# A change to a kernel

A Trainium2 kernel in raw Bass. Each change is traced through the code before it is run; then its result is given, and at the end why.

## The inputs

From the reference program:

~~~python
D_MODEL = 1024
BATCH = 1
SEQ = 128
DEPTH = 2
DEC_BATCH = 1
DEC_SEQ = 512
PAST_LEN = 128
GRID_W = 64
POOL_WINDOWS = (2, 4, 8, 16)
POOL_GROUP = 128
POOL_WIDTH = POOL_GROUP * len(POOL_WINDOWS)
N_HEADS = 8
QK_NOPE = 64
QK_ROPE = 32
QK_HEAD = QK_NOPE + QK_ROPE
V_HEAD = 64
Q_RANK = 384
KV_RANK = 256
ATTN_WIDTH = N_HEADS * V_HEAD
MIX_WIDTH = POOL_WIDTH + ATTN_WIDTH
IN_WIDTH = POOL_WIDTH + Q_RANK + KV_RANK + QK_ROPE
N_EXPERTS = 16
N_GROUPS = 4
EXPERTS_PER_GROUP = N_EXPERTS // N_GROUPS
TOP_K = 2
D_EXPERT = 256
ROPE_BASE = 10000.0
EPS = 1e-6
Q_BLOCK = 128
kernel_name = 'hybrid_pool_mla_moe_diffusion_step'
_drawn_inputs = setup_inputs
def setup_inputs(seed: int = 0) -> dict:
    key = jax.random.key(seed)
    ks = jax.random.split(key, 32)
    def nrm(k, shape, s):
        return jax.random.normal(k, shape, jnp.float32) * s
    def gain(k, shape):
        return 1.0 + 0.05 * jax.random.normal(k, shape, jnp.float32)
    return {
        'x_prompt': nrm(ks[0], (BATCH, SEQ, D_MODEL), 1.0),
        'x_sample': nrm(ks[1], (DEC_BATCH, DEC_SEQ, D_MODEL), 1.0),
        'cache_ckv': nrm(ks[2], (DEC_BATCH, DEPTH, PAST_LEN, KV_RANK), 1.0),
        'cache_krope': nrm(ks[3], (DEC_BATCH, DEPTH, PAST_LEN, QK_ROPE), 1.0),
        'c': nrm(ks[4], (DEC_BATCH, D_MODEL), 1.0),
        'c_ctx': nrm(ks[5], (D_MODEL,), 1.0),
        'ada_w': nrm(ks[6], (DEPTH, D_MODEL, 6 * D_MODEL), 0.5 * D_MODEL ** -0.5),
        'ada_b': nrm(ks[7], (DEPTH, 6 * D_MODEL), 0.02),
        'norm1_g': gain(ks[8], (DEPTH, D_MODEL)),
        'norm2_g': gain(ks[9], (DEPTH, D_MODEL)),
        'w_in': nrm(ks[10], (DEPTH, D_MODEL, IN_WIDTH), D_MODEL ** -0.5),
        'pool_w': nrm(ks[11], (DEPTH, len(POOL_WINDOWS), POOL_GROUP, POOL_GROUP), POOL_GROUP ** -0.5),
        'pool_scale': gain(ks[12], (DEPTH, POOL_WIDTH)),
        'q_a_norm_g': gain(ks[13], (DEPTH, Q_RANK)),
        'w_uq': nrm(ks[14], (DEPTH, Q_RANK, N_HEADS * QK_HEAD), Q_RANK ** -0.5),
        'kv_a_norm_g': gain(ks[15], (DEPTH, KV_RANK)),
        'w_ukv': nrm(ks[16], (DEPTH, KV_RANK, N_HEADS * (QK_NOPE + V_HEAD)), KV_RANK ** -0.5),
        'q_norm_g': gain(ks[17], (DEPTH, QK_HEAD)),
        'k_norm_g': gain(ks[18], (DEPTH, QK_HEAD)),
        'w_out': nrm(ks[19], (DEPTH, MIX_WIDTH, D_MODEL), MIX_WIDTH ** -0.5),
        'router_w': nrm(ks[20], (D_MODEL, N_EXPERTS), D_MODEL ** -0.5),
        'router_b': nrm(ks[21], (N_EXPERTS,), 0.01),
        'w_gate': nrm(ks[22], (DEPTH, N_EXPERTS, D_MODEL, D_EXPERT), D_MODEL ** -0.5),
        'w_up': nrm(ks[23], (DEPTH, N_EXPERTS, D_MODEL, D_EXPERT), D_MODEL ** -0.5),
        'w_down': nrm(ks[24], (DEPTH, N_EXPERTS, D_EXPERT, D_MODEL), D_EXPERT ** -0.5),
    }
def setup_inputs(seed=0):
    import zlib
    import numpy as np
    out = dict(_drawn_inputs(seed))
    spreads = {}
    factors = {'cache_ckv': 2.916,
     'cache_krope': 5.507,
     'q_a_norm_g': 6.488,
     'q_norm_g': 8.0,
     'k_norm_g': 8.0}
    for name, (base, spread) in spreads.items():
        noise = np.random.default_rng([zlib.crc32(name.encode()), seed]).standard_normal(out[name].shape)
        drawn = base * np.exp(spread * noise) if base else spread * noise
        out[name] = jnp.asarray(drawn.astype(out[name].dtype))
    for name, factor in factors.items():
        out[name] = (out[name] * factor).astype(out[name].dtype)
    return out
~~~

## The kernel

This version passes the check below. Parts that the changes do not touch are left out, as marked.

~~~python
from contextlib import ExitStack
import numpy as np
import concourse.bass as bass
from concourse import mybir
F32 = mybir.dt.float32
F16 = mybir.dt.float16
I32 = mybir.dt.int32
U32 = mybir.dt.uint32
ALU = mybir.AluOpType
ACT = mybir.ActivationFunctionType
AX = mybir.AxisListType
P = 128
DEPTH = 2
D = 1024
DC = D // P
SEQ, DEC = 128, 512
NT = (SEQ + DEC) // P
NTOK = NT * P
# ... lines 19 to 23 left out
NOPE, ROPE, VH = 64, 32, 64
QH = NOPE + ROPE
QR, KVR = 384, 256
QC, KC = QR // P, KVR // P
INW = POOLW + QR + KVR + ROPE
NE, EG, GE = 16, 4, 4
DE = 256
# ... lines 31 to 37 left out
HALF = 512
CH = 64
NSTEP = 18
NSTEP_MIN = 2 * NTOK // P
NCHUNK = 2 * NSTEP
NSLOT = NSTEP * P
RING = 5
# ... lines 45 to 66 left out
def constants():
    cols, at = [], {}
    def put(name, a):
        full = np.zeros((P, a.shape[1]), np.float32)
        full[:a.shape[0]] = a
        at[name] = (sum(c.shape[1] for c in cols), a.shape[1])
        cols.append(full)
    put("ident", np.eye(P, dtype=np.float32))
    sel = np.zeros((P, 8), np.float32)
    for j in range(4):
# ... lines 77 to 82 stand in the diff
    col = np.tile(np.arange(GRID_W), rows).astype(np.float32)
    ang = np.concatenate([row[:, None] * inv, col[:, None] * inv], -1).astype(np.float32)
    for name, f in (("cos", np.cos), ("sin", np.sin)):
# ... lines 86 to 93 left out
    put("edge", np.tile(edge.reshape(1, -1), (P, 1)))
# ... lines 95 to 102 left out
    half("step", np.tile(np.arange(NSTEP)[None], (P, 1)))
    half("token", np.arange(NT)[None] * P + i[:, None])
    put("ones", np.ones((P, P), np.float32))
# ... lines 106 to 112 stand in the diff
def step_kernel(nc, x_prompt, x_sample, cache_ckv, cache_krope, c, c_ctx, ada_w, ada_b, norm1_g, norm2_g, w_in, pool_w,
# ... lines 114 to 116 left out
    with es:
        def sb(name, shape, dt=F32):
            return es.enter_context(nc.sbuf_tensor(name, shape, dt))
        def sem(name):
            return es.enter_context(nc.semaphore(name))
        x = sb("x", [P, NT, D])
        actT = sb("actT", [P, DC, NTOK])
        big = sb("big", [P, 39552])
# ... lines 125 to 135 left out
        off = sb("off", [P, 2, NE])
# ... lines 137 to 144 left out
        ss = sb("ss", [P, 2 * NT])
        rs = sb("rs", [P, 2 * NT])
# ... lines 147 to 159 left out
        def k_(name):
            a, n = const_at[name]
            return cst[:, a:a + n]
# ... lines 163 to 165 left out
        def view(t, lo, shape):
            n = int(np.prod(shape))
            v = t[:, lo:lo + n]
            if len(shape) == 2:
                return v.rearrange("p (a b) -> p a b", b=shape[1])
            if len(shape) == 3:
                return v.rearrange("p (a b c) -> p a b c", b=shape[1], c=shape[2])
            return v
        def at(lo, *shape):
            return view(big, lo, shape)
# ... lines 176 to 178 left out
        def layer_views(l):
# ... lines 180 to 189 left out
            vw.qT = at(0, H, NTOK)
            vw.kT = at(6144, H, NKT * P)
            vw.V = [at(22016 + H * VH * i, H * VH) for i in range(CTX)] + [at(5120, H * VH)]
# ... lines 193 to 199 stand in the diff
        ckvT = [at(29440 + 256 * i, KC, P) for i in range(2)]
# ... lines 201 to 205 left out
        ss2 = at(35328, 2 * NT)
# ... lines 207 to 216 left out
        flat = actT[:, :, :].rearrange("p a b -> p (a b)")
# ... lines 218 to 223 stand in the diff
        wd = [at(6144 * s + 4096, 2, D) for s in range(RING)]
        half_gu = flat[:, 0:4096]
        half_d = at(30720, 2 * D)
# ... lines 227 to 229 left out
        def slot_of(e):
            return (e + 1) % RING
        def loads_of(s, e):
            return fifths(e + (RING + 1 - s if s > 0 else 1)) * 48
        def loads_before(s, l):
            return 48 + l * 48 * sum(slot_of(e) == s for e in range(NE))
        rt = 28672
        sel_s = view(big, rt, (NT * EG, GE))
        sig = view(big, rt + 80, (NT * EG, GE))
        lgt = view(big, rt + 2750, (NT, NE))
# ... lines 240 to 249 left out
        pick = view(big, rt + 1570, (2, NT))
        least = view(big, rt + 160, (NE, NTOK // CH))
# ... lines 252 to 258 left out
        n_more_s = big[:, 35680:35681].bitcast(I32)
        eslot = big[:, 35690:35690 + NCHUNK].bitcast(I32)
        is_ctx = big[:, 35740:35740 + NSTEP]
        is_ctx1 = big[:, 35760:35761]
        slot_p = big[:, rt + 2690:rt + 2695].bitcast(F16)
# ... lines 264 to 269 stand in the diff
        xg = xn[0]
# ... lines 271 to 275 left out
        bank = [es.enter_context(nc.psum_tensor(f"bank{i}", [P, HALF], F32)) for i in range(4, 8)]
        pair = [es.enter_context(nc.psum_tensor(f"pair{i}", [P, 2 * HALF], F32)) for i in range(2)]
        tb4, tb5, o6, a7 = bank
        kv_bank = [o6, a7]
# ... lines 280 to 285 stand in the diff
        y_rows = nc.dram_tensor("y_rows", [NSLOT, D], F32, kind="Internal").ap()
        mod_rows = nc.dram_tensor("mod_rows", [len(GROUPS), 2, 2 * D], F32, kind="Internal").ap()
# ... lines 288 to 297 left out
        ld_w = [sem(f"ld_w{s}") for s in range(RING)]
        y_fill = sem("y_fill")
        out_done = sem("out_done")
        c_in = [sem(f"c_in{t}") for t in range(NT)]
        cond_t, cond_s, start_d = sem("cond_t"), sem("cond_s"), sem("start_d")
        per_layer = {}
        def lsem(name, count):
            per_layer[name] = (sem(name), count)
            return per_layer[name][0]
        dv, pl = sem("dve_chain"), sem("pool_chain")
        x_sq, x_rs, h_ready = lsem("x_sq", 3 * NT), lsem("x_rs", 2 * NT), lsem("h_ready", 2 * NT)
# ... lines 309 to 315 stand in the diff
        h_st = [lsem("h_st0", 48), lsem("h_st1", 32)]
        in_mm, in_act, in_dve = (lsem(n, NT + NG) for n in ("in_mm", "in_act", "in_dve"))
        low_sq, low_r = (lsem(n, NT) for n in ("low_sq", "low_r"))
        q_mm, q_sq, q_ss, q_rs, q_n, q_rd = (lsem(n, NT) for n in ("q_mm", "q_sq", "q_ss", "q_rs", "q_n", "q_rd"))
        kv_mm, k_sq, k_ss, k_rs, v_cp, k_n, k_rd, krr_s = (lsem(n, NT + 1) for n in (
            "kv_mm", "k_sq", "k_ss", "k_rs", "v_cp", "k_n", "k_rd", "krr_s"))
        keep_s, keep_out, pool_z = lsem("keep_s", 1), lsem("keep_out", 16), lsem("pool_z", 1)
        pool_d, pool_mm, pool_ea, pool_ed = (lsem(n, NG) for n in ("pool_d", "pool_mm", "pool_ea", "pool_ed"))
        s_sc, s_mx, s_exp, s_nm, s_pt, s_pta, s_ptb = (lsem(n, NU) for n in (
            "s_sc", "s_mx", "s_exp", "s_nm", "s_pt", "s_pta", "s_ptb"))
        cx_sc, cx_mx, cx_exp, cx_nm, cx_pt, cx_ptc = (lsem(n, 2) for n in (
            "cx_sc", "cx_mx", "cx_exp", "cx_nm", "cx_pt", "cx_ptc"))
        s_pv, s_oc = lsem("s_pv", 1 + NGRP), lsem("s_oc", 1 + NGRP // 2)
        op_mm, op_g, op_x = (lsem(n, 2 * NT) for n in ("op_mm", "op_g", "op_x"))
        r_mask, r_tot, r_pe1, r_idx, r_slot, r_fin, y_done = (lsem(n, 1) for n in (
# ... lines 331 to 336 left out
        def passed(s, l):
            return next((n for t, n in per_layer.values() if t is s), 0) * l
        ctx_of = lambda t: 0 if t == 0 else 1
# ... lines 340 to 344 left out
        def _(sp):
# ... lines 346 to 358 left out
            def load_layer(l, expert_done):
# ... lines 360 to 375 left out
                expert_done(12)
# ... lines 377 to 382 stand in the diff
            sp.dma_start(crow[0:8], c_ctx.rearrange("(k p) -> k p", p=P)).then_inc(ld_cond, 16)
# ... lines 384 to 401 left out
            for l in range(DEPTH):
# ... lines 403 to 445 left out
                sp.dma_start(vw.gain, norm2_g[l].rearrange("(a n) -> a n", a=1).broadcast_to([P, D])).then_inc(ld_sg, 16)
                b_t, b_ta, b_td, b_sil, b_act, b_at, b_atc, b_sel, b_yd, gate_mm, up_mm, dn_mm, b_st, *w_s = by_layer[l]
                def load_expert(e):
                    s = slot_of(e)
                    sp.dma_start(wgu[s][:, :, 0:DE], w_gate[l, e].rearrange("(k p) n -> p k n", p=P)).then_inc(ld_w[s], 16)
                    sp.dma_start(wgu[s][:, :, DE:2 * DE], w_up[l, e].rearrange("(k p) n -> p k n", p=P)).then_inc(ld_w[s], 16)
                    sp.dma_start(wd[s][:, :, :], w_down[l, e].rearrange("(k p) n -> p k n", p=P)).then_inc(ld_w[s], 16)
                def expert_done(e):
                    steps = sp.value_load(fin[0:1, e:e + 1], min_val=1, max_val=NSTEP)
                    sp.wait_ge(dn_mm, steps)
# ... lines 456 to 466 stand in the diff
                sp.wait_ge(r_slot, L(r_slot) + 1)
# ... lines 468 to 470 left out
                sp.wait_ge(r_fin, L(r_fin) + 1)
# ... lines 472 to 477 left out
            for t in range(NT):
                sp.wait_ge(c_x, done + t + 1)
                dst = y_prompt[0] if t == 0 else y_sample[0, (t - 1) * P:t * P, :]
# ... lines 481 to 483 left out
        def _(pe):
# ... lines 485 to 519 left out
            def stay_awake(dst, n):
                for _ in range(n):
                    mm(dst[:, :], ident, cst[:, 0:HALF], start=True, stop=True, skip_group_check=True)
# ... lines 523 to 526 left out
            for l in range(DEPTH):
# ... lines 528 to 755 left out
                pe.wait_ge(s_oc, L(s_oc) + 1 + NGRP // 2)
# ... lines 757 to 763 stand in the diff
                        pe.wait_ge(xt_d, L(xt_d) + NT - 1)
                    elif j >= 2:
                        if j % 2 == 0:
                            pe.wait_ge(xt_a, L(xt_a) + j // 2)
                        else:
                            pe.wait_ge(xt_d, L(xt_d) + (j - 1) // 2)
                    for k in range(4):
# ... lines 771 to 788 stand in the diff
                else:
                    pe.wait_ge(ada_ev, len(GROUPS))
                pe.wait_ge(ld_route, 32)
                for k in range(DC):
# ... lines 793 to 825 stand in the diff
                mm(pos[:, 0:NT, :], k16("upto"), mask16[:, :, :], start=True, stop=False, skip_group_check=True)
                for i in range(NT):
                    after = NT - i
                    m = mm(pos[:, i + 1:i + 1 + after, :], k16("ones16"),
# ... lines 830 to 842 stand in the diff
                    for k in ks:
                        m = tr(pair[0][:, k * P:(k + 1) * P], xg[:, k * P:(k + 1) * P], ident)
                    return m
                def step(n, last):
                    first = pe.value_load(ech[0:1, bass.ds(n * 2, 1)], min_val=0, max_val=NE - 1)
                    place = pe.value_load(eslot[0:1, bass.ds(n * 2, 1)], min_val=0, max_val=RING - 1)
                    w_a, w_d = w_s
# ... lines 850 to 883 left out
                    pe.wait_ge(w_a, n * 3 + 3)
                    pe.wait_ge(w_d, n * 3 + 3)
                    for j in range(2):
                        for k in range(2):
                            if j == 0:
                                pe.wait_ge(b_atc, n * 2 + (k + 1))
                            for h in range(2):
                                m = mm(pair[1][CH * h:CH * h + CH, j * HALF:(j + 1) * HALF], acT[:, k, CH * h:CH * h + CH],
                                       weights(h, 4096 + k * D + j * HALF, HALF), start=(k == 0), stop=(k == 1),
                                       tile_position=(0, CH * h), skip_group_check=True)
# ... lines 894 to 903 stand in the diff
        @block.scalar
        def _(act):
# ... lines 906 to 909 left out
            f(condT[:, :, 0:2], a7[:, 0:16].rearrange("p (c k) -> p k c", k=DC), ACT.Silu).then_inc(cond_s, 1)
# ... lines 911 to 920 left out
            for l in range(DEPTH):
# ... lines 922 to 1065 left out
                    if NU <= un < NU + 2:
                        pool_evac(un - NU)
# ... lines 1068 to 1080 stand in the diff
                        .then_inc(x_sq, 1)
                def store_h2(t):
                    act.wait_ge(h_ready, L(h_ready) + NT + t + 1)
                    act.dma_start(h2_rows[t * P:(t + 1) * P, :], xn[t % 2]).then_inc(h_st[t % 2], 16)
                def sig_exp(n, a, b):
# ... lines 1086 to 1104 stand in the diff
                    act.wait_ge(b_t, n)
                    f(xgT[:, 0:4, :], pair[0][:, 0:HALF].rearrange("p (k n) -> p k n", n=P), ACT.Copy).then_inc(b_ta, 1)
                w_a = w_s[0]
                def half_weights(n):
                    second = act.value_load(ech[0:1, bass.ds(n * 2 + 1, 1)], min_val=0, max_val=NE - 1)
                    place = act.value_load(eslot[0:1, bass.ds(n * 2 + 1, 1)], min_val=0, max_val=RING - 1)
                    slot = wring[:, bass.ds(place, 1), :].rearrange("p a n -> p (a n)")
                    mine = slice(0, 4)
                    def gu(part):
                        pieces = lambda q: q.rearrange("p (k c n) -> p k c n", c=2, n=DE)[:, mine, part, :]
                        return f(pieces(half_gu), pieces(slot[:, 0:4096]), ACT.Copy)
                    for s in range(RING):
                        act.wait_ge(ld_w[s], loads_of(s, second) + loads_before(s, l))
                    return gu, lambda: f(half_d[:, 0 * D:0 * D + D], slot[:, 4096 + 0 * D:4096 + 0 * D + D], ACT.Copy)
                def step(n, last):
                    act.wait_ge(gate_mm, n + 1)
                    f(sil, tb4[:, 0:DE], ACT.Silu).then_inc(b_sil, 1)
                    for k in range(2):
                        act.wait_ge(b_at, n * 2 + (k + 1))
                        f(acT[:, k, :], (o6, a7)[k][:, 0:P], ACT.Copy).then_inc(b_atc, 1)
                    if not last:
                        rows_copy(n + 2)
                        gu, down = half_weights(n + 1)
                        gu(0).then_inc(w_a, 1)
                        gu(1).then_inc(w_a, 1)
                    act.wait_ge(dn_mm, n + 1)
                    if not last:
                        down().then_inc(w_a, 1)
# ... lines 1133 to 1149 stand in the diff
                act.wait_ge(b_st, n_more * 16 + 32)
                act.sem_inc(y_done, 1)
        @block.gpsimd
        def _(pool):
            tt, ts = nc.gpsimd.tensor_tensor, nc.gpsimd.tensor_scalar
# ... lines 1155 to 1157 left out
            for l in range(DEPTH):
                vw = lay[l]
                def link(ins):
# ... lines 1161 to 1168 stand in the diff
                    pool.wait_ge(low_sq, L(low_sq) + t + 1)
                    ts(low_ss[:, t, 0:1], low_ss[:, t, 0:1], 1.0 / QR, EPS, ALU.mult, ALU.add)
                    link(ts(low_ss[:, t, 1:2], low_ss[:, t, 1:2], 1.0 / KVR, EPS, ALU.mult, ALU.add))
                    tt(low_rs[:, t, :], low_ss[:, t, :], mhalf[:, 0:2], ALU.pow).then_inc(low_r, 1)
                def rope_key(j):
# ... lines 1174 to 1178 left out
                    if not 1 <= kt <= NT - 1:
                        tt(krr[:, kt, :], kr[:, kt, :], gk[:, NOPE:QH], ALU.mult).then_inc(krr_s, 1)
# ... lines 1181 to 1198 left out
                def pool_group(g):
                    if g == G_ORDER[0]:
                        pool.wait_ge(pool_z, L(pool_z) + 1)
                    src, bufs = vw.u[:, g, :], (vw.pa, vw.pb)
# ... lines 1203 to 1210 left out
                    for first, n in ((CTX0, SEQ), (LAT0, DEC)):
                        link(tt(w[:, first:first + 8], w[:, first:first + 8], e[:, 0:8], ALU.mult))
                        link(tt(w[:, first + n - 8:first + n], w[:, first + n - 8:first + n], e[:, 8:16], ALU.mult))
                    link(ts(w[:, GAP:PW - GAP], w[:, GAP:PW - GAP], 1.0 / WINDOWS[g], 0.0, ALU.mult, ALU.add))
# ... lines 1215 to 1221 stand in the diff
                        row_rs(3)
                        row_rs(4)
# ... lines 1224 to 1244 left out
                    if n >= 0:
# ... lines 1246 to 1248 left out
                            pool.wait_ge(pool_d, L(pool_d) + n)
# ... lines 1250 to 1257 stand in the diff
                    row_rs2(t)
# ... lines 1259 to 1269 left out
                pool.wait_ge(r_fin, L(r_fin) + 1)
                n_steps = pool.value_load(fin[0:1, NE - 1:NE], min_val=NSTEP_MIN, max_val=NSTEP)
                for b in range(1, NSTEP):
                    if b < NSTEP_MIN:
                        gather(b)
                    else:
                        with pool.If(n_steps > b):
# ... lines 1277 to 1282 stand in the diff
                            bass.IndirectOffsetOnAxis(ap=slot_i[:, w * NT + t:w * NT + t + 1], axis=0))\
                            .then_inc(c_in[t], 16)
        @block.vector
        def _(ve):
# ... lines 1287 to 1292 left out
            def link(ins):
                ins.then_inc(dv, 1)
                chain[0] += 1
                ve.wait_ge(dv, chain[0])
# ... lines 1297 to 1327 left out
            for l in range(DEPTH):
# ... lines 1329 to 1335 left out
                def norm2(t):
                    ve.wait_ge(x_rs, L(x_rs) + NT + t + 1)
                    if t >= 2:
                        ve.wait_ge(h_st[t % 2], L(h_st[t % 2]) + 16 * (t // 2))
                    c2 = ctx_of(t)
                    link(v.scalar_tensor_tensor(xn[t % 2], x[:, t, :], rs[:, NT + t:NT + t + 1], vw.G[:, c2, :], ALU.mult,
                                                ALU.mult))
                    v.tensor_tensor(xn[t % 2], xn[t % 2], vw.S[:, c2, :], ALU.add).then_inc(h_ready, 1)
# ... lines 1344 to 1346 left out
                def evac_h(t):
                    ve.wait_ge(t_mm, L(t_mm) + TURN_AT["h", t] + 1)
                    cols, src = slice(t * P, (t + 1) * P), tb5[:, :].rearrange("p (k n) -> p k n", n=P)
                    c2 = ctx_of(t)
                    for k in range(4):
                        m = v.tensor_scalar(actT[:, 4 + k, cols], src[:, k, :], gcol[:, 4 + k, c2:c2 + 1],
# ... lines 1353 to 1362 stand in the diff
                    ve.wait_ge(in_act, L(in_act) + t + 1)
# ... lines 1364 to 1367 left out
                    src, to = in_bank(t), cn[t % 2]
                    stt = v.scalar_tensor_tensor
# ... lines 1370 to 1573 left out
                for c2 in range(2):
                    v.scalar_tensor_tensor(vw.G[:, c2, :], vw.G[:, c2, :], 1.0, vw.gain, ALU.add, ALU.mult).then_inc(dv, 1)
                    chain[0] += 1
                ve.wait_ge(off_mm, L(off_mm) + 1)
                v.tensor_tensor(off2[:, :, :], a7[0:2, 0:NE].unsqueeze(1).broadcast_to([2, 2, NE]),
# ... lines 1579 to 1588 stand in the diff
                    b = val.unsqueeze(2).broadcast_to([P, q, n, n])
                    low_b = k_("lower").rearrange("p (i j) -> p i j", j=n).unsqueeze(1).broadcast_to([P, q, n, n])
# ... lines 1591 to 1595 left out
                def select(n, a, b):
                    qs = slice(a * EG, b * EG)
                    sg, se = sig[:, qs, :], sel_s[:, qs, :]
                    by_tile = lambda q: q.rearrange("p (t g) k -> p t (g k)", g=EG)
                    ve.wait_ge(r_e, L(r_e) + n)
                    link(ts(sg, sg, 1.0, None, ALU.add))
                    link(v.reciprocal(sg, sg))
                    link(tt(by_tile(se), by_tile(sg), rb[:, :].unsqueeze(1).broadcast_to([P, b - a, NE]), ALU.add))
                    ranks(rank[:, qs, :], se, cmp8[:, qs], GE)
                    link(stt(wsel[:, qs, :], rank[:, qs, :], 2.0, se, ALU.is_lt, ALU.mult))
                    link(red(gsc[:, a:b, :].rearrange("p t g -> p (t g)"), wsel[:, qs, :], AX.X, ALU.add))
                    ranks(best[:, a:b, :], gsc[:, a:b, :], gcmp8[:, a:b], EG)
                    link(ts(best[:, a:b, :], best[:, a:b, :], 1.0, None, ALU.is_lt))
                    return stt(mask16[:, a:b, :].rearrange("p t (g k) -> p (t g) k", k=GE), rank[:, qs, :], 2.0,
# ... lines 1610 to 1622 stand in the diff
                    xs = x[:, t, n * HALF:(n + 1) * HALF]
                    tt(xs, xs, vw.out_s[j % 2], ALU.add).then_inc(op_x, 1)
                    if j == 0:
# ... lines 1626 to 1652 stand in the diff
                link(red(nb, least, AX.X, ALU.add))
                link(v.tensor_tensor_scan(startx[:, 1:NE + 1], k_("ones")[:, 0:NE], nb, 0.0, ALU.mult, ALU.add))
# ... lines 1655 to 1688 left out
                def rows_copy(n):
                    ve.wait_ge(b_t, n)
                    v.tensor_copy(xgT[:, 4:8, :], pair[0][:, HALF:2 * HALF].rearrange("p (k n) -> p k n", n=P)).then_inc(b_td, 1)
                w_d = w_s[1]
                def half_weights(n):
                    second = ve.value_load(ech[0:1, bass.ds(n * 2 + 1, 1)], min_val=0, max_val=NE - 1)
                    place = ve.value_load(eslot[0:1, bass.ds(n * 2 + 1, 1)], min_val=0, max_val=RING - 1)
                    slot = wring[:, bass.ds(place, 1), :].rearrange("p a n -> p (a n)")
                    mine = slice(4, 8)
                    def gu(part):
                        pieces = lambda q: q.rearrange("p (k c n) -> p k c n", c=2, n=DE)[:, mine, part, :]
                        return v.tensor_copy(pieces(half_gu), pieces(slot[:, 0:4096]))
# ... lines 1701 to 1711 stand in the diff
                link(tt(gts, gts, bc(den, NE), ALU.mult))
# ... lines 1713 to 1719 left out
                    m = red(gates2[:, w * NT:(w + 1) * NT], prod[:, w], AX.X, ALU.add)
# ... lines 1721 to 1727 stand in the diff
                    ve.wait_ge(b_sil, n + 1)
# ... lines 1729 to 1732 left out
                    if not last:
                        rows_copy(n + 2)
                        gu, down = half_weights(n + 1)
                        gu(0).then_inc(w_d, 1)
                        gu(1).then_inc(w_d, 1)
# ... lines 1738 to 1755 left out
    table, at = constants()
# ... lines 1757 to 1769 left out
~~~

## The check

Each version is built for the chip and then run in the instruction-level simulator with its race detector on. The run must end, and the outputs must be finite and agree with the reference within bounds. A version can fail by a data race, a semaphore race, a deadlock, NaN or inf, wrong values, a read of memory that it has not written, or a refusal by the build. The simulator fills memory that was never written with NaN and refuses most reads of bytes that still belong to an earlier tile.

## Change 1, to the kernel above

~~~diff
--- before.py
+++ after.py
@@ -77,6 +77,10 @@
         for c in range(2):
             sel[32 * j + c, 2 * j + c] = 1
     put("sel", sel)
+    pick = np.zeros((P, 2 * NE), np.float32)
+    for p in range(P):
+        pick[p, p % (2 * NE)] = 1
+    put("pick", pick)
     rows = DEC // GRID_W
     inv = (np.float32(10000.0) ** (-np.arange(ROPE // 4, dtype=np.float32) / np.float32(ROPE // 4))).astype(np.float32)
     row = np.repeat(np.arange(rows), GRID_W).astype(np.float32)
@@ -106,7 +110,7 @@
     put("lower", np.tile((i[:4, None] > i[None, :4]).astype(np.float32).reshape(1, -1), (P, 1)))
     put("chunk", np.tile(np.arange(NCHUNK, dtype=np.float32)[None], (P, 1)))
     least = np.tile((np.arange(NTOK // CH) * CH).astype(np.float32), (NE, 1))
-    least[0, 0] = -1
+    least[0, 0:2] = -1
     put("least", np.tile(least.reshape(1, -1), (P, 1)))
     put("mhalf", np.full((P, 8), -0.5, np.float32))
     return np.concatenate(cols, 1), at
@@ -193,7 +197,7 @@
             vw.probT_c = at(20512, H, P)
             vw.S, vw.G, vw.gain = at(0, 2, D), at(2048, 2, D), at(4096, D)
             vw.out_s = [at(5120 + HALF * i, HALF) for i in range(2)]
-            vw.xT = [at(22016, 4, NTOK), at(18432, 4, NTOK)]
+            vw.xT = [at(22016 + D * i, DC, P) for i in range(2)]
             return vw
         lay = [layer_views(l) for l in range(DEPTH)]
         cqT = [at(28672 + 384 * i, QC, P) for i in range(2)]
@@ -218,6 +222,7 @@
         probT = [flat[:, 0:2 * NLK * 2 * P].rearrange("p (a k n) -> p a k n", a=2, n=2 * P),
                  big[:, 34688:34688 + 2 * NLK * 2 * P].rearrange("p (a k n) -> p a k n", a=2, n=2 * P)]
         rwg = at(37248, DC * 2, NE).rearrange("p (k c) e -> p k c e", c=2)
+        rw32 = at(37248, DC, 2 * NE)
         gate = at(37504, 2, D)
         wring = at(0, RING, 6144)
         wgu = [at(6144 * s, DC, 2 * DE) for s in range(RING)]
@@ -264,6 +269,7 @@
         slot_q = big[:, rt + 2700:rt + 2705].bitcast(F16)
         onep = big[:, rt + 2840:rt + 3480].bitcast(F16).rearrange("p (j n) -> p j n", n=P)
         oneb = big[:, rt + 3480:rt + 3480 + 2 * NT * NSTEP // 2].bitcast(F16).rearrange("p (j n) -> p j n", n=NSTEP)
+        part_l = [view(big, rt + 3700 + P * i, (P,)) for i in range(2)]
         slot_a = big[:, rt + 3610:rt + 3620].bitcast(U32)
         slot_b = big[:, rt + 3620:rt + 3630].bitcast(U32)
         prod = view(big, rt + 2520, (2, NT, NE))
@@ -280,6 +286,8 @@
         ctx_bank = [o6, tb5]
         def score_bank(un):
             return pair[(un + 1) % 2]
+        def logits(t):
+            return a7[:, 256 + t * NE:256 + (t + 1) * NE] if t < NT - 1 else o6[:, P:P + NE]
         def in_bank(s):
             return pair[1] if s == 1 else pair[0]
         h2_rows = nc.dram_tensor("h2_rows", [NTOK, D], F32, kind="Internal").ap()
@@ -309,7 +317,8 @@
         t_mm, t_a, t_d = (lsem(n, NTURN) for n in ("t_mm", "t_a", "t_d"))
         xt_mm, xt_a, xt_d = lsem("xt_mm", 2 * NT), lsem("xt_a", NT + 1), lsem("xt_d", NT)
         r_one, r_gate = lsem("r_one", 2), lsem("r_gate", 1)
-        r_mm, r_l, r_e = lsem("r_mm", 3), lsem("r_l", 2), lsem("r_e", 2)
+        r_pt, r_ps, r_mm, r_l, r_e = (lsem(n, c) for n, c in (
+            ("r_pt", NT), ("r_ps", NT), ("r_mm", NT), ("r_l", 2), ("r_e", 2)))
         col2_mm, col2_ev, rwg_s, off_mm, off_s = (lsem(n, c) for n, c in (
             ("col2_mm", 2), ("col2_ev", 2), ("rwg_s", 1), ("off_mm", 2), ("off_s", 2)))
         ld_gn2, ld_pw = sem("ld_gn2"), sem("ld_pw")
@@ -377,6 +386,8 @@
                 sp.dma_start(vw.wukv[:, :, :], w_ukv[l].rearrange("(k p) n -> p k n", p=P)).then_inc(ld_ukv, 16)
                 sp.dma_start(vw.wuq[:, :, :], w_uq[l].rearrange("(k p) n -> p k n", p=P)).then_inc(ld_uq, 16)
                 expert_done(13)
+                if l > 0:
+                    sp.wait_ge(c_in[NT - 1], l * 32)
                 sp.dma_start(vw.win_p[:, :, :], w_in[l, :, 0:POOLW].rearrange("(k p) n -> p k n", p=P)).then_inc(ld_winp, 16)
                 sp.dma_start(pscale[:, :], pool_scale[l].rearrange("(g p) -> p g", p=P),
                              allow_slow_non_contiguous=True).then_inc(ld_winp, 16)
@@ -456,11 +467,11 @@
                 load_expert(0)
                 sp.wait_ge(pool_d, L(pool_d) + NG)
                 sp.wait_ge(pool_mm, L(pool_mm) + NG)
-                sp.wait_ge(op_mm, L(op_mm) + NT)
+                sp.wait_ge(op_mm, L(op_mm) + 2 * NT - 1)
                 load_expert(1)
                 sp.wait_ge(op_g, L(op_g) + 2 * NT)
                 spread(gate, 3 * l + 2, D, ld_gate)
-                sp.wait_ge(r_mm, L(r_mm) + 3)
+                sp.wait_ge(r_pt, L(r_pt) + NT)
                 load_expert(2)
                 sp.wait_ge(op_x, L(op_x) + 2 * NT)
                 sp.wait_ge(r_gate, L(r_gate) + 1)
@@ -757,7 +768,7 @@
                 pe.wait_ge(pool_ea, L(pool_ea) + NG)
                 pe.wait_ge(pool_ed, L(pool_ed) + NG)
                 def turn_x(j):
-                    n, t = divmod(j, NT)
+                    t, n = divmod(j, 2)
                     pe.wait_ge(op_x, L(op_x) + j + 1)
                     if j == 2 * NT - 1:
                         pe.wait_ge(xt_a, L(xt_a) + NT)
@@ -771,18 +782,27 @@
                         dst = (tb4, tb5)[k // 2 if j == 2 * NT - 1 else j % 2]
                         m = tr(dst[:, k * P:(k + 1) * P], x[:, t, (4 * n + k) * P:(4 * n + k + 1) * P], ident)
                     m.then_inc(xt_mm, 1)
-                def logits(t):
-                    return o6[:, t * NE:(t + 1) * NE] if t < 3 else pair[1][:, (4 - t) * HALF:(4 - t) * HALF + NE]
-                def route(t, ks):
-                    if ks[0] == 0:
-                        pe.wait_ge(rwg_s, L(rwg_s) + 1)
-                    last = t if ks[-1] < 4 else NT + t
-                    pe.wait_ge(xt_a, L(xt_a) + last // 2 + 1 + (last == 2 * NT - 1))
-                    pe.wait_ge(xt_d, L(xt_d) + (last + 1) // 2)
-                    for k in ks:
-                        m = mm(logits(t), vw.xT[k // 4][:, k % 4, t * P:(t + 1) * P], rwg[:, k, ctx_of(t), :], start=(k == 0),
-                               stop=(k == DC - 1))
-                    return m
+                def part_logits(t, n):
+                    pe.wait_ge(xt_a, L(xt_a) + t + 1 + (t == NT - 1 and n == 1))
+                    if n == 1:
+                        pe.wait_ge(xt_d, L(xt_d) + t + 1)
+                    if t == NT - 1 and n == 0:
+                        pe.wait_ge(r_ps, L(r_ps) + NT - 1)
+                    for i in range(4):
+                        m = mm(o6[32 * i:32 * i + 32, (t % 4) * P:(t % 4 + 1) * P], rw32[:, 4 * n + i, :],
+                               vw.xT[t % 2][:, 4 * n + i, :], start=(n == 0), stop=(n == 1), tile_position=(0, 32 * i),
+                               skip_group_check=True)
+                    if n == 1:
+                        m.then_inc(r_pt, 1)
+                def sum_logits(t):
+                    pe.wait_ge(r_ps, L(r_ps) + t + 1)
+                    if t == 0:
+                        pe.wait_ge(off_s, L(off_s) + 2)
+                    if t == 2:
+                        pe.wait_ge(r_l, L(r_l) + 1)
+                    c2 = ctx_of(t)
+                    mm(logits(t), part_l[t % 2], k_("pick")[:, c2 * NE:(c2 + 1) * NE], start=True, stop=True,
+                       skip_group_check=True).then_inc(r_mm, 1)
                 pe.wait_ge(rwg_s, L(rwg_s) + 1)
                 if l == 0:
                     pe.wait_ge(ada_cs, 2)
@@ -793,33 +813,32 @@
                     m = mm(a7[0:2, 0:NE], s2col[:, k, :], rw[:, k, :], start=(k == 0), stop=(k == DC - 1))
                 m.then_inc(off_mm, 1)
                 for j in range(2 * NT):
-                    n, t = divmod(j, NT)
+                    t, n = divmod(j, 2)
                     if t == 0:
                         pe.wait_ge(ld_wo[n], (l + 1) * 16)
                     if j >= 4:
                         pe.wait_ge(op_g, L(op_g) + j - 3)
-                    dst = pair[(j % 4) // 2][:, (j % 2) * HALF:(j % 2 + 1) * HALF]
+                    dst = pair[t % 2][:, n * HALF:(n + 1) * HALF]
                     for k in range(DC):
                         if k == 4 and j > 0:
                             turn_x(j - 1)
+                            if j >= 3 and j % 2 == 1:
+                                part_logits((j - 3) // 2, 0)
+                                part_logits((j - 3) // 2, 1)
+                            if j >= 4 and j % 2 == 0:
+                                sum_logits((j - 4) // 2)
                         m = mm(dst, actT[:, k, t * P:(t + 1) * P], vw.wo[n][:, k, :], start=(k == 0), stop=(k == DC - 1))
                     m.then_inc(op_mm, 1)
                     if j == 0:
                         pe.wait_ge(off_s, L(off_s) + 1)
                         mm(a7[:, 2 * NE:4 * NE], k_("ones")[0:2, :], off2[:, :, :].rearrange("p a b -> p (a b)"),
                            start=True, stop=True).then_inc(off_mm, 1)
-                    if 6 <= j <= 8:
-                        m = route(j - 6, range(DC))
-                        if j == 8:
-                            m.then_inc(r_mm, 1)
-                            pe.wait_ge(op_g, L(op_g) + 8)
-                            route(3, range(4))
-                            route(4, range(4))
-                route(3, range(4, DC)).then_inc(r_mm, 1)
+                sum_logits(NT - 2)
+                part_logits(NT - 1, 0)
                 turn_x(2 * NT - 1)
-                route(4, range(4, DC)).then_inc(r_mm, 1)
-                pe.wait_ge(off_s, L(off_s) + 2)
-                stay_awake(a7, 4)
+                part_logits(NT - 1, 1)
+                sum_logits(NT - 1)
+                stay_awake(tb4, 4)
                 pe.wait_ge(r_mask, L(r_mask) + 1)
                 pe.wait_ge(op_g, L(op_g) + 2 * NT)
                 pos = pair[0][:, 0:(NT + 1) * NE].rearrange("p (t e) -> p t e", e=NE)
@@ -830,13 +849,17 @@
                            mask16[:, i, :].unsqueeze(1).broadcast_to([P, after, NE]), start=False, stop=(i == NT - 1),
                            skip_group_check=True)
                 m.then_inc(r_tot, 1)
-                stay_awake(a7, 5)
+                stay_awake(a7, 4)
                 for j in range(2 * NT):
                     if j % NT == 0:
                         pe.wait_ge(r_one, L(r_one) + j // NT + 1)
                     m = mm(pair[1][:, 0:NSTEP], onep[:, j, :], oneb[:, j, :], start=(j == 0), stop=(j == 2 * NT - 1))
                 m.then_inc(r_pe1, 1)
-                stay_awake(a7, 6)
+                stay_awake(a7, 4)
+                pe.wait_ge(r_slot, L(r_slot) + 1)
+                pe.wait_ge(r_fin, L(r_fin) + 1)
+                n_more = pe.value_load(n_more_s[0:1, 0:1], min_val=NSTEP_MIN - 1, max_val=NSTEP - 1)
+                stay_awake(a7, 2)
                 g_in = moe_in[l]
                 b_t, b_ta, b_td, b_sil, b_act, b_at, b_atc, b_sel, b_yd, gate_mm, up_mm, dn_mm, b_st, *w_s = by_layer[l]
                 def turn_rows(ks):
@@ -894,10 +917,6 @@
                     m.then_inc(dn_mm, 1)
                 pe.wait_ge(g_in, 16)
                 turn_rows(range(DC)).then_inc(b_t, 1)
-                stay_awake(a7, 1)
-                pe.wait_ge(r_slot, L(r_slot) + 1)
-                pe.wait_ge(r_fin, L(r_fin) + 1)
-                n_more = pe.value_load(n_more_s[0:1, 0:1], min_val=NSTEP_MIN - 1, max_val=NSTEP - 1)
                 with pe.Fori(0, n_more) as i:
                     step(i, False)
                 step(n_more, True)
@@ -1068,13 +1087,15 @@
                 pool_evac(2)
                 pool_evac(3)
                 def evac_x(j):
-                    n, t = divmod(j, NT)
+                    t, n = divmod(j, 2)
                     act.wait_ge(xt_mm, L(xt_mm) + j + 1)
+                    if t >= 2:
+                        act.wait_ge(r_pt, L(r_pt) + t - 1)
                     m = 2 if j == 2 * NT - 1 else 4
-                    f(vw.xT[n][:, 0:m, t * P:(t + 1) * P],
+                    f(vw.xT[t % 2][:, 4 * n:4 * n + m, :],
                       tb4[:, 0:m * P].rearrange("p (k n) -> p k n", n=P), ACT.Copy).then_inc(xt_a, 1)
                 def half_squares(j):
-                    n, t = divmod(j, NT)
+                    t, n = divmod(j, 2)
                     act.wait_ge(op_x, L(op_x) + j + 1)
                     act.wait_ge(x_sq, L(x_sq) + NT + j)
                     f(sq_x[:, 0:HALF], x[:, t, n * HALF:(n + 1) * HALF], ACT.Square, scale=ROOT, accum_out=ss2[:, j:j + 1])\
@@ -1086,19 +1107,23 @@
                     act.wait_ge(r_l, L(r_l) + n)
                     f(sig[:, a * EG:b * EG, :], lgt[:, a:b, :].rearrange("p t (g k) -> p (t g) k", k=GE), ACT.Exp, scale=-1.0)\
                         .then_inc(r_e, 1)
+                def part_copy(t):
+                    act.wait_ge(r_pt, L(r_pt) + t + 1)
+                    if t >= 2:
+                        act.wait_ge(r_mm, L(r_mm) + t - 1)
+                    f(part_l[t % 2], o6[:, (t % 4) * P:(t % 4 + 1) * P], ACT.Copy).then_inc(r_ps, 1)
                 for j in range(2 * NT):
                     if j % 2 == 1:
                         evac_x(j - 1)
-                    if j == 9:
-                        store_h2(3)
+                        if j >= 3:
+                            part_copy((j - 3) // 2)
+                            store_h2((j - 3) // 2)
                     half_squares(j)
-                    if j in (7, 8):
-                        store_h2(j - 7)
-                    if j == 8:
-                        store_h2(2)
-                        sig_exp(1, 0, 3)
+                    if j == 6:
+                        sig_exp(1, 0, 2)
                 evac_x(2 * NT - 1)
-                sig_exp(2, 3, NT)
+                part_copy(NT - 1)
+                sig_exp(2, 2, NT)
                 store_h2(NT - 1)
                 b_t, b_ta, b_td, b_sil, b_act, b_at, b_atc, b_sel, b_yd, gate_mm, up_mm, dn_mm, b_st, *w_s = by_layer[l]
                 def rows_copy(n):
@@ -1133,17 +1158,19 @@
                     act.wait_ge(b_yd, n + 2)
                     act.dma_start(y_rows[bass.ds(n * P, P), :], yb).then_inc(b_st, 16)
                 act.sem_inc(b_st, 16)
+                act.wait_ge(op_mm, L(op_mm) + 2 * NT)
+                act.wait_ge(ld_w[slot_of(0)], loads_of(slot_of(0), 0) + loads_before(slot_of(0), l))
+                pieces = lambda q: q.rearrange("p (k c n) -> p k c n", c=2, n=DE)
+                for part in range(2):
+                    f(pieces(half_gu)[:, :, part, :], pieces(wring[:, slot_of(0), 0:4096])[:, :, part, :], ACT.Copy)\
+                        .then_inc(w_a, 1)
+                act.wait_ge(y_fill, 16 * (NSTEP - NSTEP_MIN))
                 act.wait_ge(r_fin, L(r_fin) + 1)
                 act.wait_ge(r_slot, L(r_slot) + 1)
-                act.wait_ge(r_mm, L(r_mm) + 3)
-                act.wait_ge(y_fill, 16 * (NSTEP - NSTEP_MIN))
                 n_more = act.value_load(n_more_s[0:1, 0:1], min_val=NSTEP_MIN - 1, max_val=NSTEP - 1)
-                gu, down = half_weights(0)
-                gu(0).then_inc(w_a, 1)
-                gu(1).then_inc(w_a, 1)
                 rows_copy(1)
                 act.wait_ge(r_gate, L(r_gate) + 1)
-                down().then_inc(w_a, 1)
+                f(half_d[:, 0:D], wring[:, slot_of(0), 4096:4096 + D], ACT.Copy).then_inc(w_a, 1)
                 with act.Fori(0, n_more) as i:
                     step(i, False)
                 step(n_more, True)
@@ -1161,8 +1188,8 @@
                     ins.then_inc(pl, 1)
                     chain[0] += 1
                     pool.wait_ge(pl, chain[0])
-                def row_rs(j):
-                    pool.wait_ge(x_sq, L(x_sq) + j + 1)
+                def row_rs(j, l=l):
+                    pool.wait_ge(x_sq, passed(x_sq, l) + j + 1)
                     link(ts(ss[:, j:j + 1], ss[:, j:j + 1], 1.0, EPS, ALU.mult, ALU.add))
                     tt(rs[:, j:j + 1], ss[:, j:j + 1], mhalf[:, 0:1], ALU.pow).then_inc(x_rs, 1)
                 def low_rs_of(t):
@@ -1215,7 +1242,7 @@
                     tt(vw.u[:, g, GAP:PW - GAP], w[:, GAP:PW - GAP], vw.u[:, g, GAP:PW - GAP], ALU.subtract)\
                         .then_inc(pool_d, 1)
                 pool.wait_ge(ld_cond, 16 * 3)
-                for t in range(3):
+                for t in range(0 if l == 0 else 1, 3):
                     row_rs(t)
                 for s in range(STEPS + 1):
                     if s == 0:
@@ -1250,8 +1277,8 @@
                         pool_group(G_ORDER[n])
                 def row_rs2(t):
                     j = NT + t
-                    pool.wait_ge(x_sq, L(x_sq) + NT + j + 1)
-                    link(tt(ss[:, j:j + 1], ss2[:, t:t + 1], ss2[:, j:j + 1], ALU.add))
+                    pool.wait_ge(x_sq, L(x_sq) + NT + 2 * t + 2)
+                    link(tt(ss[:, j:j + 1], ss2[:, 2 * t:2 * t + 1], ss2[:, 2 * t + 1:2 * t + 2], ALU.add))
                     link(ts(ss[:, j:j + 1], ss[:, j:j + 1], 1.0, EPS, ALU.mult, ALU.add))
                     tt(rs[:, j:j + 1], ss[:, j:j + 1], mhalf[:, 0:1], ALU.pow).then_inc(x_rs, 1)
                 for t in range(NT):
@@ -1277,6 +1304,8 @@
                             gather(b)
                 pool.wait_ge(y_done, L(y_done) + 1)
                 for t in range(NT):
+                    if t == NT - 1 and l + 1 < DEPTH:
+                        row_rs(0, l + 1)
                     for w in range(2):
                         nc.gpsimd.indirect_dma_start(
                             vw.comb[2 * t + w], None, y_rows,
@@ -1353,10 +1382,12 @@
                                             scol[:, 4 + k, c2:c2 + 1], ALU.mult, ALU.add)
                     m.then_inc(t_d, 1)
                 def evac_x(j):
-                    n, t = divmod(j, NT)
+                    t, n = divmod(j, 2)
                     ve.wait_ge(xt_mm, L(xt_mm) + j + 1)
+                    if t >= 2:
+                        ve.wait_ge(r_pt, L(r_pt) + t - 1)
                     m = 2 if j == 2 * NT - 1 else 0
-                    v.tensor_copy(vw.xT[n][:, m:4, t * P:(t + 1) * P],
+                    v.tensor_copy(vw.xT[t % 2][:, 4 * n + m:4 * n + 4, :],
                                   tb5[:, m * P:HALF].rearrange("p (k n) -> p k n", n=P)).then_inc(xt_d, 1)
                 def low_norm(t):
                     ve.wait_ge(low_r, L(low_r) + t + 1)
@@ -1579,10 +1610,9 @@
                                 ident[0:2, 0:2].unsqueeze(2).broadcast_to([2, 2, NE]), ALU.mult).then_inc(off_s, 1)
                 tt, ts, red, stt = v.tensor_tensor, v.tensor_scalar, v.tensor_reduce, v.scalar_tensor_tensor
                 def scale_logits(t):
-                    ve.wait_ge(r_mm, L(r_mm) + max(1, t - 1))
+                    ve.wait_ge(r_mm, L(r_mm) + t + 1)
                     ve.wait_ge(x_rs, L(x_rs) + NT + t + 1)
-                    src = o6[:, t * NE:(t + 1) * NE] if t < 3 else pair[1][:, (4 - t) * HALF:(4 - t) * HALF + NE]
-                    return stt(lgt[:, t, :], src, rs[:, NT + t:NT + t + 1], off[:, ctx_of(t), :], ALU.mult, ALU.add)
+                    return stt(lgt[:, t, :], logits(t), rs[:, NT + t:NT + t + 1], off[:, ctx_of(t), :], ALU.mult, ALU.add)
                 def ranks(out, val, cmp, n):
                     q = val.shape[1]
                     a = val.unsqueeze(3).broadcast_to([P, q, n, n])
@@ -1610,13 +1640,13 @@
                                best[:, a:b, :].rearrange("p t g -> p (t g)").unsqueeze(2).broadcast_to([P, (b - a) * EG, GE]),
                                ALU.is_lt, ALU.mult)
                 for j in range(2 * NT):
-                    n, t = divmod(j, NT)
+                    t, n = divmod(j, 2)
                     if j % 2 == 0 and j > 0:
                         evac_x(j - 1)
                     ve.wait_ge(op_mm, L(op_mm) + j + 1)
                     if j >= 2:
                         ve.wait_ge(op_x, L(op_x) + j - 1)
-                    src = pair[(j % 4) // 2][:, (j % 2) * HALF:(j % 2 + 1) * HALF]
+                    src = pair[t % 2][:, n * HALF:(n + 1) * HALF]
                     v.tensor_tensor(vw.out_s[j % 2], src, gate[:, ctx_of(t), n * HALF:(n + 1) * HALF], ALU.mult)\
                         .then_inc(op_g, 1)
                     ve.wait_ge(op_g, L(op_g) + j + 1)
@@ -1626,27 +1656,28 @@
                         ve.wait_ge(off_mm, L(off_mm) + 2)
                         v.tensor_copy(off[:, :, :], a7[:, 2 * NE:4 * NE].rearrange("p (a b) -> p a b", b=NE)).then_inc(off_s, 1)
                         v.memset(startx[:, 0:1], 0.0)
-                    if 6 <= j <= 8:
-                        norm2(j - 6)
+                    if j == 6:
+                        ve.wait_ge(off_s, L(off_s) + 2)
+                        scale_logits(0)
+                        scale_logits(1).then_inc(r_l, 1)
+                    if j >= 2 and j % 2 == 0:
+                        norm2(j // 2 - 1)
+                    if j == 6:
+                        link(select(1, 0, 2))
                     if j == 8:
-                        ve.wait_ge(off_s, L(off_s) + 2)
-                        for i in range(3):
-                            m = scale_logits(i)
-                        m.then_inc(r_l, 1)
-                        link(select(1, 0, 3))
-                        norm2(3)
                         ve.wait_ge(h_st[0], L(h_st[0]) + 16 * 2)
                         link(gain_half(0))
                 ve.wait_ge(op_x, L(op_x) + 2 * NT)
                 gain_half(1).then_inc(dv, 1)
                 chain[0] += 1
+                evac_x(2 * NT - 1)
+                scale_logits(2)
                 scale_logits(3)
-                evac_x(2 * NT - 1)
                 ve.wait_ge(dv, chain[0])
                 ve.wait_ge(x_rs, L(x_rs) + 2 * NT)
                 stt(xn[0], xn[0], rs[:, 2 * NT - 1:2 * NT], vw.S[:, 1, :], ALU.mult, ALU.add).then_inc(h_ready, 1)
                 scale_logits(4).then_inc(r_l, 1)
-                select(2, 3, NT).then_inc(r_mask, 1)
+                select(2, 2, NT).then_inc(r_mask, 1)
                 ve.wait_ge(r_tot, L(r_tot) + 1)
                 tot = pair[0][:, NT * NE:(NT + 1) * NE]
                 link(tt(least, bc(tot, NTOK // CH), k_("least").rearrange("p (e k) -> p e k", k=NTOK // CH), ALU.is_gt))
@@ -1701,11 +1732,6 @@
                     for s in range(RING):
                         ve.wait_ge(ld_w[s], loads_of(s, second) + loads_before(s, l))
                     return gu, lambda: v.tensor_copy(half_d[:, 1 * D:1 * D + D], slot[:, 4096 + 1 * D:4096 + 1 * D + D])
-                n_more = ve.value_load(n_more_s[0:1, 0:1], min_val=NSTEP_MIN - 1, max_val=NSTEP - 1)
-                gu, down = half_weights(0)
-                gu(0).then_inc(w_d, 1)
-                gu(1).then_inc(w_d, 1)
-                rows_copy(1)
                 link(tt(gts, sig.rearrange("p (t g) k -> p t (g k)", g=EG), mask16[:, :, :], ALU.mult))
                 link(red(den, gts, AX.X, ALU.add))
                 link(v.reciprocal(den, den))
@@ -1721,7 +1747,11 @@
                 link(m)
                 ve.sem_inc(r_gate, 1)
                 ve.sem_inc(b_yd, 1)
-                down().then_inc(w_d, 1)
+                ve.sem_inc(w_d, 2)
+                rows_copy(1)
+                ve.wait_ge(ld_w[slot_of(0)], loads_of(slot_of(0), 0) + loads_before(slot_of(0), l))
+                v.tensor_copy(half_d[:, D:2 * D], wring[:, slot_of(0), 4096 + D:4096 + 2 * D]).then_inc(w_d, 1)
+                n_more = ve.value_load(n_more_s[0:1, 0:1], min_val=NSTEP_MIN - 1, max_val=NSTEP - 1)
                 ve.wait_ge(ld_gate, 64 * l + 64)
                 link(tt(gate[:, 0, :], gate[:, 0, :], gate[:, 1, :], ALU.subtract))
                 def step(n, last):
~~~

### Trace

1. The diff in order.
 - Constants: table `pick` [P, 32]; `least[0, 0:2] = -1`.
 - `vw.xT` becomes two [P, 8, 128] buffers at 22016 and 23040. `rw32` aliases `rwg`; `part_l` is at rt+3700.
 - `logits` goes in a7[256..] for t<4 and o6[128:144] for t=4. Semaphores `r_pt`, `r_ps` are new; `r_mm` counts 5.
 - SP: a `c_in[NT - 1]` wait, `op_mm` 2NT-1, `r_pt` NT.
 - PE: tile-major order, `part_logits`, `sum_logits`, `stay_awake` banks, earlier `n_more`.
 - ACT: `evac_x`, `half_squares`, `part_copy`, store order, first-step weight copies.
 - Pool: `row_rs(0, l + 1)` moved earlier; `row_rs2` indices.
 - DVE: `evac_x`, logit scaling, select split 0:2 and 2:5, first-step weights.

2. Is the new logit arithmetic right? `rw32[:, 4n+i, :]` is [128, 32] with column c*16+e, the same bytes as `rwg`. Quadrant i of o6 receives chunk i (n=0, start) plus chunk 4+i (n=1, stop). The output starts at partition 32i with tile_position (0, 32i), which match. `pick[p, p % 32] = 1`, sliced at c2*16, sums four quadrants into [token, 16]. All eight k chunks enter once. The arithmetic holds.

3. Can a `start` wipe a pending sum? The Trainium skill's PSUM page says the start clears the bits of the bank in the written quadrants, not the data. For t=0..3 the n=0 and n=1 calls are adjacent. For t=4 only `turn_x(9)` lies between, in tb4/tb5. No other group in o6 is open.

4. Bank o6, PE write against ACT read. `part_logits(t)` runs at j=2t+3; `sum_logits(t-1)` runs at j=2t+2 and waits `r_ps` >= t. For t=1: j=5, after `r_ps` 1 at j=4. For t=4, `sum_logits(3)` precedes it with `r_ps` 4. `sum_logits(4)` writes o6 after `r_ps` 5. No overlap remains.

5. Bank a7, PE write against DVE read. DVE's `scale_logits(0)` and `(1)` come after `op_mm` 7, and `sum_logits(1)` is issued within j=6 before that increment. The skill's TensorE page states matmuls complete in program order. `sum_logits(2)` waits `r_l` 1. DVE then reads tiles 2 and 3 after `evac_x(9)`, whose `xt_mm` 10 follows `sum_logits(3)`. The offset read is covered by `off_s` 2 in `sum_logits(0)`. Later awake matmuls in a7 follow `r_mask`; the earlier ones in tb4 follow ACT's last evacuation (`xt_a` 6). Closed.

6. Buffer xT reuse. t=2 overwrites xT[0]: both evacuators wait `r_pt` 1. t=4 waits `r_pt` 3, which is `part_logits(2)`. part_l[0] at t=2 waits `r_mm` 1; t=4 waits 3. Expert 2 uses slot 3 (18432..24576), waiting `r_pt` 5. Expert 1 uses slot 2, with `op_mm` 9: n=0 is last used at j=8, so count 9 is exact.

7. Does the loop deadlock? First trips: PE j=3 runs `turn_x(2)` (`op_x` 3, `xt_a` 1), then part 0 (`xt_a` 1, `xt_d` 1 from DVE's start of j=2). ACT j=3: `evac_x(2)`, `part_copy(0)`, then `store_h2(0)`, needing `norm2(0)` at DVE j=2, which needs `x_sq` NT+2 from half_squares(1). Middle: DVE j=6 needs `r_mm` 2, from PE j=6 with `r_ps` 2 at ACT j=5. `select(1)` needs `r_e` 1 at ACT j=6, after `r_l` 1. `norm2(2)` needs the store of tile 0, at ACT j=3. DVE j=8 needs `h_st[0]` 32, stored at ACT j=7. Last: `part_copy(3)` needs `r_pt` 4 from PE j=9, which needs `xt_d` 4 at DVE j=8. `turn_x(9)` needs `xt_a` 5, `xt_d` 4, `op_x` 10. Each is supplied earlier.

8. Row sums. `ss2[:, 2t]` and `2t+1` match j=2t+n; `x_sq` NT+2t+2 covers both. The counts are 3NT for `x_sq` and 2NT for `x_rs`, unchanged.

9. Do two chunks for expert 0 overflow? Worst case with at most 64 rows for expert 0: the other fifteen give at most 15+19=34 chunks, plus 2 is 36 = NCHUNK. That just fits. The first step is then wholly expert 0, so fixed `slot_of(0)` = 1 is correct.

10. First-step weights. ACT copies all of `half_gu` after `op_mm` 2NT, so the out projection has finished reading actT. The load count is `fifths(5)*48` plus the base, by the same formula as before. `w_a` gets 2+1 and `w_d` gets 2+1, equal to the n=0 waits of 3. `half_d` spans 30720..32768 and covers onep, slot_a and part_l. ACT waits `r_gate`, and DVE writes its part after the same gate work, which follows `r_pe1` and all `r_mm`. DVE's first later write of `half_gu` follows `b_sil`, thus the gate matmuls, thus `w_a`.

11. `y_fill` is now waited after the gate/up copies. Its source is not printed. The wait still precedes the step loop that stores to `y_rows`, and the count has no layer term, so it is a one-time fill.

12. `row_rs(0, l + 1)` sits before the last tile's gathers. It needs ACT's square of tile 0, which needs combine 0, whose gather is issued at t=0. Could SP's wait on `c_in[4]` = 32 block that? The printed lines put wukv and wuq before it, and only win_p and later loads behind it. ACT's opening lines of the next layer are left out; nothing printed makes tile 0's square depend on win_p. The `x_rs` order across layers is kept, and the range starting at 1 avoids a repeat.

13. `ld_wo[1]` is now needed at j=1 instead of j=5. Its load lines are left out; the printed SP waits on `op_mm` stand after the wo phase, ahead of `load_expert(1)`. Space grows by 128 bytes in the constant table; part_l ends at 32628, inside big. Other tenants there are not all printed.

14. Forecast: no fault follows from the printed lines. The riskiest new access is DVE's read of a7 beside PE's sums, closed by `op_mm` 7, `r_l` 1 and `xt_mm` 10. The residual risk is the early row 0 wait together with SP's `c_in` wait, and the hidden tenants of part_l. A pass is expected.

Verdict before the run: it passes the check (chance of passing: 77 in 100).

### Result

The version passed the check. It also gave the right result on a Trainium2 chip.

## Why change 1 passed

A near version failed with a data race:

~~~text
PsumBankConflict: PSUM bank conflict (core 0): PE WRITE(bank7) and the earlier DVE READ(bank7) both use PSUM bank 3, partitions 0-31, and nothing orders them: the earlier instruction is DVE instruction #381 and engine PE is only synchronized with DVE instructions through #379.
[cut]
~~~

From that version to this one:

~~~diff
--- before.py
+++ after.py
@@ -840,6 +840,4 @@
                 sum_logits(NT - 1)
                 stay_awake(tb4, 4)
-                pe.wait_ge(off_s, L(off_s) + 2)
-                stay_awake(a7, 4)
                 pe.wait_ge(r_mask, L(r_mask) + 1)
                 pe.wait_ge(op_g, L(op_g) + 2 * NT)
~~~

The place most easily broken is bank a7, which holds the logits of tiles 0 to 3. DVE reads tiles 2 and 3 late, in `scale_logits(2)` and `scale_logits(3)` after `evac_x(2 * NT - 1)`. Before the mask PE then has left only the last part and the sum of tile 4, both in o6, and its keep-warm matmuls, and each keep-warm matmul writes a whole bank.

This version issues the first of them as `stay_awake(tb4, 4)`. Their last ACT reader is covered by the `xt_a` 6 wait in `part_logits(NT - 1, 1)`. The a7 bursts stand after `pe.wait_ge(r_mask, L(r_mask) + 1)`. `r_mask` comes from `select(2, 2, NT)`, which waits for `r_e` 2, hence `r_l` 2 on `scale_logits(4)`, behind both reads.

The near version adds `stay_awake(a7, 4)` before that wait, behind only `off_s` 2, which `sum_logits(0)` had already waited for. `r_l` 1 covers only tiles 0 and 1. The message reports a PE write and a DVE read of `bank7`, which is a7. DVE #379 is likely `evac_x(9)`, known to PE through `xt_d` 5. DVE #381 is likely one of the two late logit reads.

The message supplies the missing order. The PSUM page of the Trainium skill supplies the rule that two engines may not use one bank and quadrant at once.

The trace in hindsight. The forecast was right. Step 5 decided it: a7 awake matmuls "follow `r_mask`", and the earlier ones use tb4 after `xt_a` 6. That is exactly the order the near version loses. Step 14 names the a7 read as the riskiest access, though its closing list leaves `r_mask` to step 5.



Steps 12 and 13 rested on left-out lines: ACT's opening of the next layer, the `ld_wo` loads and other tenants near `part_l`. Step 6 relied on the unprinted place of `vw.wo`, and step 11 on the unprinted source of `y_fill`. The pass settles in the simulator that the early `row_rs(0, l + 1)` with SP's `c_in` wait does not deadlock, and that no such overlap spoils these inputs. Step 9's worst case of 36 chunks recounts correctly; routing that reaches it is not run.

To carry over. When logits move to another PSUM bank, list every dummy matmul that writes that bank and check that a wait after the last reader, not just after an earlier batch of readers, stands before it.
